# A change to a kernel

A Trainium2 kernel in raw Bass. Each change is traced through the code before it is run; then its result is given, and at the end why.

## The inputs

From the reference program:

~~~python
D_MODEL = 1024
BATCH = 1
SEQ = 512
DEPTH = 1
HEAD_DIM = 64
N_ATTN_HEADS = 8
N_HGRN_HEADS = 8
ATTN_WIDTH = N_ATTN_HEADS * HEAD_DIM
HGRN_WIDTH = N_HGRN_HEADS * HEAD_DIM
MIX_WIDTH = ATTN_WIDTH + HGRN_WIDTH
IN_PROJ_WIDTH = 3 * ATTN_WIDTH + 4 * HGRN_WIDTH
DILATED_CONFIGS = ((128, 1), (512, 4), (2048, 16))
ATTN_BLOCK = 128
HGRN_CHUNK = 32
N_GROUPS = 4
EXPERTS_PER_GROUP = 8
N_EXPERTS = N_GROUPS * EXPERTS_PER_GROUP
EXPERT_TOP_K = 2
D_EXPERT = 512
MOE_BLOCK = 128
EPS = 1e-6
DEPTH_2 = 2
GRID_W = 64
CTX_LEN = 256
N_EVEN = (DEPTH_2 + 1) // 2
N_ODD = DEPTH_2 // 2
D_FF = 4 * D_MODEL
N_MOD = 6
F32 = jnp.float32
MLA_HEADS = 8
MLA_NOPE = 64
MLA_ROPE = 32
MLA_V = 64
MLA_QK = MLA_NOPE + MLA_ROPE
MLA_Q_RANK = 3 * D_MODEL // 8
MLA_KV_RANK = D_MODEL // 4
ROPE_THETA = 10000.0
Q_BLOCK = 128
GLA_HEADS = 4
GLA_DK = 64
GLA_DV = 128
GLA_GATE_RANK = 16
GLA_GATE_NORM = 16.0
GLA_CHUNK = 64
GDN_HEADS = 8
GDN_DK = 64
GDN_DV = 128
GDN_CONV = 3
GDN_CHUNK = 64
def setup_inputs(seed=0):
    out = dict(first_inputs(seed))
    for name, value in second_inputs(seed + 1).items():
        if name != "x":
            out[name + "_2"] = value
    return out
def setup_inputs(seed=0):
    import zlib
    import numpy as np
    out = dict(_drawn_inputs(seed))
    spreads = {}
    factors = {'b_group': 4.838,
     'b_router': 4.939,
     'norm1_w_2': 2.678,
     'mla_q_norm_2': 8.0,
     'mla_w_uq_2': 3.189,
     'mla_kv_norm_2': 8.0,
     'gla_gate_bias_2': 8.0,
     'gla_o_norm_2': 7.632,
     'gdn_o_norm_2': 27.261,
     'norm2_w_2': 5.972}
    for name, (base, spread) in spreads.items():
        noise = np.random.default_rng([zlib.crc32(name.encode()), seed]).standard_normal(out[name].shape)
        drawn = base * np.exp(spread * noise) if base else spread * noise
        out[name] = jnp.asarray(drawn.astype(out[name].dtype))
    for name, factor in factors.items():
        out[name] = (out[name] * factor).astype(out[name].dtype)
    return out
~~~

## The kernel

This version passes the check below. Parts that the changes do not touch are left out, as marked.

~~~python
from contextlib import ExitStack
import numpy as np
import concourse.bass as bass
from concourse import mybir
class Parts:
    pass
P = 128
D = 1024
KT = D // P
S = 512
CTX = 256
TT = S + CTX
BANK = 512
EPS = 1e-6
HEADS = 8
FP = mybir.dt.float32
# ... lines 17 to 50 left out
    mult = ((dist >= 0) & (dist <= 128)) * 1.0 + ((dist >= 0) & (dist % 4 == 0)) + ((dist >= 0) & (dist % 16 == 0))
# ... lines 52 to 58 left out
    cos, sin = np.ones((P, TT)), np.zeros((P, TT))
    rot = np.zeros((P, 32))
# ... lines 61 to 84 left out
def setup(nc, ctx, d):
    E = Parts()
    E.nc, E.d = nc, d
    E.ps = ctx.enter_context(nc.psum_tensor("ps", [P, 8 * BANK], FP))
    E.bank = lambda b, w=BANK, p=P: E.ps[0:p, b * BANK:b * BANK + w]
    E.hT = ctx.enter_context(nc.sbuf_tensor("hT", [P, KT, TT], FP))
    E.aT = ctx.enter_context(nc.sbuf_tensor("aT", [P, KT, TT], FP))
    E.vcol = ctx.enter_context(nc.sbuf_tensor("vcol", [P, 256], FP))
    E.base = ctx.enter_context(nc.sbuf_tensor("base", [P, 3 * P + 32], FP))
    E.ident, E.ones, E.blk64 = (E.base[:, i * P:(i + 1) * P] for i in range(3))
    E.fold = E.base[:, 3 * P:3 * P + 32]
    E.mod = ctx.enter_context(nc.sbuf_tensor("mod", [P, 2, 6 * KT, 2], FP))
    E.nw = ctx.enter_context(nc.sbuf_tensor("norm_weights", [P, 2, 2, KT, 2], FP))
    E.v = lambda name, i: E.vcol[:, VEC_AT[name] + i:VEC_AT[name] + i + 1]
    def sem(name):
        return nc.alloc_semaphore(name=name)
    E.sem = sem
    E.cst = lambda name: d["cst"][:, CST_AT[name][0]:CST_AT[name][0] + CST_AT[name][1]]
    return E
def opening(E, ring):
    nc, d, sem = E.nc, E.d, E.sem
    rows = (P, N_VEC - P)
    base_in, vec_in, ctx_in, x_in = sem("base_loaded"), sem("vec_loaded"), sem("ctx_loaded"), [sem(f"x_loaded{t}") for t in range(4)]
    vec_turned, x_turned, x_act, x_dve, ctx_turned, squared, rooted, diagonal = (sem(f"open_{x}") for x in (
        "vec_turned", "x_turned", "x_act", "x_dve", "ctx_turned", "squared", "rooted", "diagonal"))
    with ExitStack() as c:
        sb = lambda n, s: c.enter_context(nc.sbuf_tensor(n, s, FP))
        vrow, xr, cr, sq = sb("vec_rows", [P, 2, P]), sb("x_rows", [P, 4, D]), sb("ctx_rows", [P, 2, D]), sb("x_squares", [P, 4, D])
        total, rstd, diag = sb("x_total", [P, 4]), sb("x_rstd", [P, 4]), sb("x_diag", [P, 4, P])
# ... lines 114 to 176 left out
def ring_of(E, c, name, ws, slots=2, at_once=True, room=None, early=0):
# ... lines 178 to 181 left out
    G.loaded = [E.sem(f"{name}_w_loaded{i}") for i in range(slots)]
# ... lines 183 to 198 left out
        self.E, self.T = E, T
        self.squared, self.added = E.sem(f"{name}_squared"), E.sem(f"{name}_squares_added")
# ... lines 201 to 206 left out
    def square(self, act, n):
        if n >= 2:
            act.wait_ge(self.added, max(1, n - 2))
        act.activation(self.square_of(self.E, n, self.T), self.E.hT[:, n, 0:self.T], ACT.Square).then_inc(self.squared, 1)
# ... lines 211 to 220 left out
        sb = lambda n: c.enter_context(E.nc.sbuf_tensor(f"{name}_{n}", [P, KT, T], mybir.dt.float32r))
        self.E, self.T, self.scale, self.shift = E, T, scale, shift
        self.segs = [(0, S)] + ([(S, T)] if T > S else [])
        self.high, self.low = sb("x_high"), sb("x_low")
        self.summed, self.rooted, self.scaled, self.x_high, self.x_low = (E.sem(f"{name}_{x}") for x in (
            "summed", "rooted", "scaled", "x_high", "x_low"))
    def sums(self, pe):
        E = self.E
# ... lines 229 to 232 left out
    def root(self, act):
        E, rstd = self.E, Squares.sum_of(self.E, self.T)
        act.preload_act_table_set("natural_log_exp_and_others")
        act.wait_ge(self.summed, 1)
        act.activation(rstd, E.ps[:, 6 * BANK:6 * BANK + self.T], ACT.Ln, scale=1.0 / D, bias=EPS).then_inc(self.rooted, 1)
        act.wait_ge(self.rooted, 1)
        act.activation(rstd, rstd, ACT.Exp, scale=-0.5).then_inc(self.rooted, 1)
# ... lines 240 to 245 left out
        E, rstd, ns = self.E, Squares.sum_of(self.E, self.T), len(self.segs)
# ... lines 247 to 263 left out
    def root(self, act):
        pass
# ... lines 266 to 270 left out
        E = self.E
# ... lines 272 to 280 left out
class NormedTwice(Normed):
    def __init__(self, E, c, name, scale, shift, roots):
        Normed.__init__(self, E, c, name, TT, scale, shift)
        self.roots, self.weights = roots, c.enter_context(E.nc.sbuf_tensor(f"{name}_weights", [P, KT], FP))
# ... lines 285 to 288 left out
        at = lambda k: E.aT[:, k, 0:S]
        self.sums_out, self.log, self.inverse, self.mean, self.root2 = at(5), at(6), at(4), at(3), at(2)
        self.both, self.ctx_root = at(7), E.aT[:, 7, S:TT]
    def sums(self, pe):
        E = self.E
        pe.wait_ge(self.copied, 1)
        for row, bank in ((0, 4), (64, 5)):
            last = pe.matmul(E.bank(bank), E.ones[row:row + 1, :], self.sums_out[row:row + 1, :], start=True, stop=True)
        last.then_inc(self.summed, 1)
    def root(self, act):
        E = self.E
        act.activation(self.sums_out, E.bank(6), ACT.Copy).then_inc(self.copied, 1)
        act.activation(self.ctx_root, E.bank(7, CTX), ACT.Ln, scale=1.0 / D, bias=EPS).then_inc(self.ctx_rooted, 1)
        act.wait_ge(self.ctx_rooted, 1)
        act.activation(self.ctx_root, self.ctx_root, ACT.Exp, scale=-0.5).then_inc(self.ctx_rooted, 1)
        act.wait_ge(self.summed, 1)
        act.activation(self.log, E.bank(4), ACT.Ln, scale=1.0 / D, bias=EPS).then_inc(self.logged, 1)
        act.wait_ge(self.logged, 1)
        act.activation(self.inverse, self.log, ACT.Exp, scale=-1.0).then_inc(self.squared_root, 1)
        act.activation(self.roots, self.log, ACT.Exp, scale=-0.5).then_inc(self.first_root, 1)
        act.wait_ge(self.ratio, 1)
        act.activation(self.root2, self.mean, ACT.Ln, scale=1.0 / D, bias=EPS).then_inc(self.second_log, 1)
        act.wait_ge(self.second_log, 1)
        act.activation(self.root2, self.root2, ACT.Exp, scale=-0.5).then_inc(self.second_root, 1)
# ... lines 313 to 317 left out
        E = self.E
# ... lines 319 to 321 left out
        E = self.E
# ... lines 323 to 337 left out
        E = self.E
# ... lines 339 to 356 left out
        E = self.E
# ... lines 358 to 366 left out
def gemm(E, name, jobs, banks=8, split=None, ahead=None, normed=None, squares=None, then_fetch=None, then=None, stream=None):
    nc, sem = E.nc, E.sem
    full = sem(f"{name}_bank_full")
    ends, at = [], 0
# ... lines 371 to 373 left out
    freed = {"act": sem(f"{name}_act_freed"), "dve": sem(f"{name}_dve_freed")}
    units = [(j, u) for j, job in enumerate(jobs) for u in job["units"]]
# ... lines 376 to 380 left out
    for u, (j, (_, _, _, part)) in enumerate(units):
# ... lines 382 to 390 left out
        slots, loaded = G.slots, G.loaded
# ... lines 392 to 565 left out
def kn(w):
    return w.rearrange("(k p) n -> p k n", p=P)
def feature_unit(E, x, n0, m, t0, t1, who, ev, kt=KT):
# ... lines 569 to 571 left out
def token_unit(E, x, t0, n, who, ev, kt=KT, pick=None):
# ... lines 573 to 580 left out
def act_copy(dst, func=ACT.Copy, scale=1.0):
# ... lines 582 to 584 left out
def norm(E, name, src, dst, kt, width, T, scale, shift=None, segs=None):
    nc, sem = E.nc, E.sem
    segs = segs or [(0, T)]
    parts = [(0, min(T, BANK))] + ([(BANK, T)] if T > BANK else [])
    squared, summed, rooted, scaled = (sem(f"{name}_{x}") for x in ("squared", "summed", "rooted", "scaled"))
    with nc.sbuf_tensor(f"{name}_sq", [P, 2, T], FP) as sq, nc.sbuf_tensor(f"{name}_rstd", [P, T], FP) as rstd, \
# ... lines 591 to 620 left out
def gated_norm(E, name, o, dst, tiles, T, width, summer, scale, gate, gate_T=None):
    nc, sem = E.nc, E.sem
    squared, summed, rooted, scaled = (sem(f"{name}_{x}") for x in ("squared", "summed", "rooted", "scaled"))
    per = -(-T // BANK)
    parts = [(0, min(T, BANK))] + ([(BANK, T)] if T > BANK else [])
    with nc.sbuf_tensor(f"{name}_sq", [P, 2, T], FP) as sq, nc.sbuf_tensor(f"{name}_rstd", [P, tiles, T], FP) as rstd, \
# ... lines 627 to 660 left out
    turned, act_out, dve_out = (E.sem(f"{name}_{x}") for x in ("turned", "act_out", "dve_out"))
# ... lines 662 to 688 left out
        nc, sem = E.nc, E.sem
        self.E = E
# ... lines 691 to 694 left out
        self.loaded = [sem(f"ada_w_loaded{i}") for i in range(2)]
# ... lines 696 to 725 left out
    def copy(self, act, layer):
        act.wait_ge(self.full, self.BATCH * (layer + 1))
        act.activation(self.rows[:], self.E.bank(7), ACT.Copy).then_inc(self.copied, 1)
# ... lines 729 to 734 left out
        E, b0 = self.E, VEC_AT["ada_b_2"] + 48 * layer
# ... lines 736 to 741 left out
        for which, (name, m) in enumerate((("norm1_w_2", 1), ("norm2_w_2", 4))):
# ... lines 743 to 746 left out
    nc, d, sem = E.nc, E.d, E.sem
    hT, aT = E.hT, E.aT
    with ExitStack() as c:
        sb = lambda n, s: c.enter_context(nc.sbuf_tensor(n, s, FP))
        qkv = sb("a_qkv", [P, 12, S])
        qT, kT, V = (qkv[:, 4 * i:4 * i + 4] for i in range(3))
        H = Parts()
        H.q, later = sb("h_q", [P, 4, S]), sb("h_rest", [P, 2, KT * S])
        H.f, H.i, H.gate, H.key = (later[:, i // 2, 4 * S * (i % 2):4 * S * (i % 2 + 1)].rearrange("p (n t) -> p n t", n=4) for i in range(4))
# ... lines 756 to 802 left out
def resid_gemm(E, name, w, x, T, gate, squares=None, then_fetch=None, then=None, ahead=None):
    segs = [(0, S)] + ([(S, T)] if T > S else [])
# ... lines 805 to 811 left out
    gemm(E, name, [dict(w=kn(w[:, g * 512:(g + 1) * 512]),
                        units=[feature_unit(E, x, n * P, P, a, b, "dve", ev(4 * g + n, s, a, b))
                               for n in range(4) for s, (a, b) in enumerate(segs)]) for g in range(2)],
         split=(x, KT, T), squares=squares, then_fetch=then_fetch, then=then, ahead=ahead)
# ... lines 816 to 1139 left out
                def take(j):
                    act.wait_ge(out, j + 1)
                    act.activation(oT[:, j, :], E.bank(bank_o(j)), ACT.Copy).then_inc(taken, 1)
                    act.wait_ge(taken, j + 1)
                    if j >= 2:
                        act.wait_ge(summed, j - 1)
                    act.activation(sq[:, j % 2, :], oT[:, j, :], ACT.Square).then_inc(squared, 1)
                def root(j):
                    act.wait_ge(summed, j + 1)
                    if j >= 2:
                        act.wait_ge(scaled, j - 1)
                    act.activation(rstd[:, j % 2, :], E.bank(j % 2), ACT.Ln, scale=1.0 / 64, bias=EPS).then_inc(rooted, 1)
                    act.wait_ge(rooted, 2 * j + 1)
                    act.activation(rstd[:, j % 2, :], rstd[:, j % 2, :], ACT.Exp, scale=-0.5).then_inc(rooted, 1)
# ... lines 1154 to 1412 left out
def experts(E, R):
# ... lines 1414 to 1416 left out
    with ExitStack() as c:
# ... lines 1418 to 1432 left out
        with nc.Block() as block:
# ... lines 1434 to 1522 left out
            def _(act):
                n_pass = act.value_load(R.passes[0:1, 0:1], min_val=1, max_val=S // SLOTS)
                def take(par, step, bank=4):
                    act.activation(xg[:, par, 2 * step:2 * step + 2, :], E.bank(bank).rearrange("p (k n) -> p k n", k=2),
                                   ACT.Copy, scale=-1.0).then_inc(xg_out, 1)
# ... lines 1528 to 1625 left out
        last_in, last_out, squared, square_in = (sem(f"exp_last_{n}") for n in ("scattered", "added", "squared", "square_in"))
# ... lines 1627 to 1755 left out
def mlp(E, layer, T, W, end, ring, next_weights):
    nc, d, sem = E.nc, E.d, E.sem
    name = f"mlp{layer}"
    segs = [(0, S)] + ([(S, T)] if T > S else [])
    ns = len(segs)
    CW = D_FF // CHUNKS
    HT, ST, NT = CW // P, CW // MW, MW // P
    STEPS = 2 * ST * CHUNKS
    U = NT * ns
    unit = [(n, s, a, b) for n in range(NT) for s, (a, b) in enumerate(segs)]
# ... lines 1766 to 1883 left out
def even_mixer(E, ring, project):
# ... lines 1885 to 1887 left out
    segs = [(0, S), (S, TT)]
    with ExitStack() as c:
        sb = lambda n, s: c.enter_context(nc.sbuf_tensor(n, s, FP))
        early = ring.ring[:].rearrange("p s n -> p (s n)")
        cq, ckv = early[:, 0:3 * TT].rearrange("p (n t) -> p n t", n=3), early[:, 3 * TT:5 * TT].rearrange("p (n t) -> p n t", n=2)
        kpe = sb("kpe", [P, TT])
        gq, gk, gv, gg, glow = sb("gq", [P, 2, TT]), sb("gk", [P, 2, TT]), sb("gv", [P, 6, 512]), sb("gg", [P, 4, TT]), \
            sb("glow", [32, TT])
        X = Parts()
        X.gate_up, X.masks = sb("gla_gate_up", [32, 2, 256]), early[:, 5 * TT:5 * TT + 2 * P].rearrange("p (z n) -> p z n", z=2)
        X.loaded, X.count = sem("even_loaded"), 80
        gate_dram = nc.dram_tensor("gla_gate", [P, 4, TT], FP).ap()
        def fetch(sp):
            sp.dma_start(X.gate_up[:].rearrange("p z n -> p (z n)"), E.cst("sin")[0:32, 0:512]).then_inc(X.loaded, 16)
            sp.wait_ge(X.loaded, 16)
            for z in range(2):
                sp.dma_start(X.gate_up[16 * z:16 * z + 16, z, :], d["gla_gate_up_2"][0, z]).then_inc(X.loaded, 16)
            sp.dma_start(X.masks[:, 0, :], E.cst("fwd64")).then_inc(X.loaded, 16)
            sp.dma_start(X.masks[:, 1, :], E.cst("bwd64")).then_inc(X.loaded, 16)
# ... lines 1907 to 1916 left out
        def low_unit(a, b):
            def ev(eng, ps):
                eng.wait_ge(normed.latent_out, KT)
                eng.tensor_copy(kpe[64:96, a:b], ps[64:96, :])
                return eng.tensor_copy(glow[:, a:b], ps[0:32, :])
            return feature_unit(E, aT, 0, 96, a, b, "dve", ev)
        turns = [turned_unit(E, [gg[:, n, t * P:(t + 1) * P] for n in range(4)], (2, 3), "act" if t % 2 else "dve",
                             (act_copy if t % 2 else dve_copy)(gv[:, t, :])) for t in range(6)]
        gemm(E, "proj2", [
            dict(w=ws[0], units=feats(0, 3, cq)),
            dict(w=ws[1], units=feats(0, 2, ckv)),
            dict(w=ws[2], units=feats(0, 2, gg[:, 0:2])),
            dict(w=ws[3], units=feats(0, 2, gg[:, 2:4])),
            dict(w=ws[4], units=feats(0, 2, gq, scale=0.125)),
            dict(w=ws[5], units=feats(0, 2, gk) + turns),
        ] + [dict(w=ws[6 + h], units=feats(0, 2, gg[:, 2 * h:2 * h + 2], func=ACT.Silu)) for h in range(2)] + [
            dict(w=ws[8], second=(64, kn(w[:, 640:672])), width=96, units=[low_unit(a, b) for a, b in segs]),
# ... lines 1934 to 1942 stand in the diff
    units = [(j, i, h2, 0 if i < 4 else S) for j in range(4) for i in range(6) for h2 in range(2)]
    n = len(units)
    scored, maxed, exped, inverted, divided, turned, evac_a, evac_v, summed, latent_out, ctx_out = (sem(f"mla_{x}") for x in (
        "scored", "maxed", "exped", "inverted", "divided", "turned", "evac_act", "evac_dve", "summed", "latent_out", "ctx_out"))
    with ExitStack() as c:
        sb = lambda nm, s: c.enter_context(nc.sbuf_tensor(nm, s, FP))
# ... lines 1949 to 1952 left out
        with nc.Block() as block:
# ... lines 1954 to 1957 left out
            def _(pe):
                def scores(u):
# ... lines 1960 to 1966 left out
                    last.then_inc(scored, 1)
# ... lines 1968 to 1997 left out
            def _(act):
# ... lines 1999 to 2004 left out
                def take(u):
                    act.wait_ge(turned, u + 1)
                    if u >= 4:
                        act.wait_ge(summed, u // 2 - 1)
                    L = min(BANK, length(u))
                    act.activation(pT[:, u // 2 % 2, u % 2, 0:L], E.bank(4, L), ACT.Copy).then_inc(evac_a, 1)
# ... lines 2011 to 2026 left out
            def _(dve):
                def largest(u):
                    dve.wait_ge(scored, u + 1)
                    dve.tensor_reduce(neg[:, u:u + 1], score(u, length(u)), AX.X, ALU.max, negate=True).then_inc(maxed, 1)
# ... lines 2031 to 2033 left out
                def take(u):
                    dve.wait_ge(turned, u + 1)
                    if u >= 4:
                        dve.wait_ge(summed, u // 2 - 1)
                    if length(u) > BANK:
                        dve.tensor_copy(pT[:, u // 2 % 2, u % 2, BANK:TT], E.bank(5, TT - BANK)).then_inc(evac_v, 1)
                    else:
                        dve.sem_inc(evac_v, 1)
                for t in range(n + 3):
# ... lines 2043 to 2046 left out
                    if t >= 3:
                        take(t - 3)
# ... lines 2049 to 2053 left out
                    pool.tensor_tensor(p, p, inv[:, u:u + 1].to_broadcast([P, length(u)]), ALU.mult).then_inc(divided, 1)
GLA_C = 64
NCH = TT // GLA_C
# ... lines 2057 to 2063 stand in the diff
    pair_of = lambda i: (ORDER[i] // 2, ORDER[i] % 2)
    segs = [(0, S), (S, TT)]
    own = E.aT[:].rearrange("p k t -> p (k t)")
    St = own.rearrange("p (q s v) -> p q s v", q=4, v=P)
    sq, rstd = lambda n: E.aT[:, n, :], lambda n: E.aT[:, 5 + n, :]
    wide = lambda b: E.ps[:, b * BANK:b * BANK + TT]
    with ExitStack() as c:
# ... lines 2071 to 2077 stand in the diff
        reset = early[:, 0:TT]
        AT = lgB[:].rearrange("p a b t -> p (a b t)")[:, 0:16 * P].rearrange("p (u h i z t) -> p u h i z t", u=2, h=2, i=2, z=2)
        oT = gg
# ... lines 2081 to 2090 stand in the diff
        after_turn = lambda i: range(4 * i + 3, 4 * i + 4)
        pairs = [(j, g) for j in range(2) for g in range(3)]
        n = len(pairs)
        by_dve = lambda f: f >= NQ and (f - NQ) % 2 == 1
        acts_upto = lambda f: sum(not by_dve(x) for x in range(f + 1))
# ... lines 2096 to 2098 left out
        chunk_of = lambda z, step: (step + 8 if step < 4 else step - 4) if z == 0 else 11 - step
        place = lambda z, t: (t if z == 0 else 3 - t) if t < 4 else (t - 4 if z == 0 else 5 - t)
        with nc.Block() as block:
# ... lines 2102 to 2110 stand in the diff
                    if i >= 2:
                        pe.wait_ge(key_act, i - 1)
                        pe.wait_ge(key_dve, i - 1)
                    z, j = pair_of(i)
                    b = 3 + 2 * i if i < 2 else 3
                    for s, (t0, t1) in enumerate(segs):
                        last = pe.matmul(E.bank(b + s, t1 - t0), X.gate_up[:, z, j * P:(j + 1) * P], glow[:, t0:t1], start=True, stop=True)
                    last.then_inc(logit, 1)
                def sums(x, first, count, parts):
                    for k in range(count):
                        pe.wait_ge(squared, first + k + 1)
                        for bank, a, b in parts:
                            last = pe.matmul(E.bank(bank, b - a), E.ones, sq(first + k)[:, a:b], start=(k == 0), stop=(k == count - 1))
                    last.then_inc(summed, 1)
                def fillers(fs):
# ... lines 2126 to 2135 stand in the diff
                            if dves_upto(f - 3):
# ... lines 2137 to 2143 stand in the diff
                                                 start=(k == 0), stop=(k == 1))
                        last.then_inc(unit, 1)
                def turn_keys(i):
                    pe.wait_ge(key_mul, i + 1)
                    pe.wait_ge(biased, min(4, i + 2))
# ... lines 2149 to 2151 left out
                def gain(i):
# ... lines 2153 to 2159 left out
                    else:
                        pe.wait_ge(states, i)
                    def part(r, t, at):
# ... lines 2163 to 2176 left out
                def scores(u):
                    j, g = pairs[u]
                    pe.wait_ge(in_mul, 4 * (j + 1))
                    if u >= 2:
                        pe.wait_ge(masked, 2 * (u - 1))
                    elif u == 1:
                        pe.wait_ge(unit_act, acts_upto(len(fill) - 1))
                        pe.wait_ge(unit_dve, dves_upto(len(fill) - 1))
                    for i in range(2):
                        t = 2 * g + i
                        for z in range(2):
                            for h2 in range(2):
                                lo, at = 64 * h2, (2 * i + z) * P
# ... lines 2190 to 2192 left out
                def outputs(u):
                    j, g = pairs[u]
                    o = lambda h2: E.bank(bank_o(u, h2), 2 * P)
                    pe.wait_ge(masked, 2 * (u + 1))
                    pe.wait_ge(states, 2 * j + 2)
                    if u >= 2:
                        pe.wait_ge(taken, 2 * (u - 1))
                    else:
                        pe.wait_ge(states, 4)
# ... lines 2202 to 2216 left out
                pe.wait_ge(X.loaded, X.count)
                logits(0)
                logits(1)
                sums(cq, 0, 3, [(0, 0, S), (1, S, TT)])
                sums(ckv, 3, 2, [(2, 0, S), (7, S, TT)])
# ... lines 2222 to 2228 left out
                fillers(range(16, len(fill)))
                scores(0)
# ... lines 2231 to 2236 stand in the diff
                def bias(i):
                    act.wait_ge(logit, i + 1)
                    act.activation(lg(i), wide(3 + 2 * i if i < 2 else 3), ACT.Identity, bias=E.v("gla_gate_bias_2", ORDER[i])).then_inc(biased, 1)
                def softplus(i):
# ... lines 2241 to 2243 left out
                    act.activation(B(i), B(i), ACT.Ln, bias=1.0).then_inc(logged, 1)
                def copy_units(fs):
                    for f in fs:
                        if by_dve(f):
                            continue
# ... lines 2249 to 2255 stand in the diff
                for m in range(5):
                    act.activation(sq(m), cq[:, m, :] if m < 3 else ckv[:, m - 3, :], ACT.Square).then_inc(squared, 1)
                act.preload_act_table_set("natural_log_exp_and_others")
                bias(0)
                bias(1)
                act.wait_ge(summed, 1)
                act.activation(rstd(0), wide(0), ACT.Ln, scale=1.0 / 384, bias=EPS).then_inc(rooted, 1)
# ... lines 2263 to 2289 left out
                for u, (j, g) in enumerate(pairs):
                    act.wait_ge(out, u + 1)
                    for h2 in range(2):
                        act.activation(oT[:, 2 * j + h2, 2 * g * P:(2 * g + 2) * P], E.bank(bank_o(u, h2), 2 * P), ACT.Copy).then_inc(taken, 1)
            @block.vector
            def _(dve):
# ... lines 2296 to 2322 left out
                def copy_units(fs):
                    for f in fs:
                        if by_dve(f):
                            dve.wait_ge(unit, f + 1)
                            dve.tensor_copy(V[:, fill[f][1] // P, :], E.bank(f % 3)).then_inc(unit_dve, 1)
                def gained(i, step):
                    z, odd, p = pair_of(i)[0], step % 2, (step % 4 if step < 4 else step - 4) // 2
                    r = odd if z == 0 else 1 - odd
                    at = (7 * BANK + 256 * r if step < 4 else (5 + r) * BANK) + P * p
                    return E.ps[:, at:at + P]
                def state(i):
# ... lines 2334 to 2336 left out
                    dve.tensor_copy(St[:, q, 0, :], gained(i, 0)).then_inc(state_steps, 1)
                    for step in range(1, NCH - 1):
                        dve.wait_ge(state_steps, (NCH - 2) * i + step)
                        ch = chunk_of(z, step)
                        ins = dve.scalar_tensor_tensor(out=St[:, q, step, :], in0=St[:, q, step - 1, :], scalar=dec[:, q, ch:ch + 1],
                                                       in1=gained(i, step), op0=ALU.mult, op1=ALU.add)
                        ins.then_inc(state_steps, 1) if step < NCH - 2 else ins.then_inc(states, 1)
# ... lines 2344 to 2349 left out
                for i in range(4):
                    q, (z, j) = ORDER[i], pair_of(i)
                    dve.wait_ge(key_exp, i + 1)
                    dve.tensor_tensor(lg(i), lg(i), gk[:, j, :], ALU.mult).then_inc(key_mul, 1)
# ... lines 2354 to 2360 left out
                        negate(i + 2)
                    if i == 3:
# ... lines 2363 to 2368 stand in the diff
                        dve.wait_ge(out, u - 1)
                    for h2 in range(2):
# ... lines 2371 to 2403 stand in the diff
                def sums(k):
                    pe.wait_ge(squared, k + 1)
                    if k >= 2:
                        pe.wait_ge(logged, k - 1)
                    for a, b in segs:
# ... lines 2409 to 2501 stand in the diff
def odd_mixer(E, ring, conv_room, project):
    nc, d, sem = E.nc, E.d, E.sem
    w = d["gdn_w_in_2"][0]
    gate_dram = nc.dram_tensor("gdn_gate", [P, KT, S], FP).ap()
    with ExitStack() as c:
        sb = lambda n, s: c.enter_context(nc.sbuf_tensor(n, s, FP))
# ... lines 2508 to 2515 left out
        own = E.aT[:].rearrange("p k t -> p (k t)")
# ... lines 2517 to 2550 left out
class ChunkGates:
# ... lines 2552 to 2573 left out
    def logits(self, pe):
# ... lines 2575 to 2581 left out
        for i in range(2):
            for g in range(2):
                for z in range(2):
                    heads = self.rows[:, i, 8 * z + 4 * g:8 * z + 4 * g + 4].rearrange("o (j a) -> o a j", j=2)
# ... lines 2586 to 2619 left out
    def inputs(self, dve):
# ... lines 2621 to 2623 left out
        for z in range(2):
            ins = dve.tensor_tensor(self.x.rearrange("p s (z n) -> p s z n", z=2)[:, :, z], self.raw[:, :, z, 0, :],
# ... lines 2626 to 2650 left out
def short_conv(E, w, q, k, vc, xh, xl, ring, own, gates, constants):
# ... lines 2652 to 2654 left out
    items = [(piece(q[:, p, :]), S, 64.0) for p in range(4)] + [(k[:, :, p % 2, p // 2, :], TT, 1.0) for p in range(4)]
    sq, rstd = ([own[:, at + TT * i:at + TT * i + TT] for i in range(2)] for at in (3072, 3072 + 2 * TT))
    squared, summed, rooted, used, turned, keys_out = (sem(f"l2_{x}") for x in ("squared", "summed", "rooted", "used", "turned", "keys_out"))
    loaded, ring = ring.loaded, ring.ring[:].rearrange("p s (k n) -> p s k n", k=KT)
    with ExitStack() as c:
# ... lines 2660 to 2666 left out
        with nc.Block() as block:
# ... lines 2668 to 2711 left out
            def _(act):
                def square(e):
                    x_, T, _ = items[e]
                    if e >= 2:
                        act.wait_ge(summed, e - 1)
                    act.activation(piece(sq[e % 2][:, 0:T]), x_, ACT.Square).then_inc(squared, 1)
                def root(e):
                    _, T, scale = items[e]
                    act.preload_act_table_set("natural_log_exp_and_others")
                    act.wait_ge(summed, e + 1)
                    if e >= 2:
                        act.wait_ge(used, e - 1)
                    act.activation(rstd[e % 2][:, 0:T], E.ps[:, 6 * BANK:6 * BANK + T], ACT.Ln, scale=scale, bias=scale * EPS).then_inc(rooted, 1)
                    act.wait_ge(rooted, 2 * e + 1)
                    act.activation(rstd[e % 2][:, 0:T], rstd[e % 2][:, 0:T], ACT.Exp, scale=-0.5).then_inc(rooted, 1)
# ... lines 2727 to 2824 left out
def delta(E, G, O, room, more, gate_dram, project, constants):
    nc, d, sem = E.nc, E.d, E.sem
    with ExitStack() as c:
# ... lines 2828 to 2834 left out
        for p in range(2):
            b = {}
            for i, n in enumerate(names):
                at = 6 * p + i
# ... lines 2839 to 2862 left out
        uu, ws, vna, vnv, ds, st, sg, oo, oadd, gate_in, os_, squared, rooted, normed_p, normed_v, turned = (sem(f"delta_{n}") for n in (
# ... lines 2864 to 2875 left out
        def norm_by(eng, s, c_):
            at = 8 * (s - 8) + 4 * c_
# ... lines 2878 to 3087 left out
                def take(u, l):
                    b = B[u % 2]
                    after(act, m, u, l, 5)
                    after(act, t, u, l, 5)
                    act.activation(both(b["M"]), region(u, 0), ACT.Copy).then_inc(mc[u % 2], 1)
                    act.activation(both(b["T"]), region(u, 1), ACT.Copy).then_inc(tc[u % 2], 1)
# ... lines 3094 to 3293 left out
                def key(u, dst, by, who):
                    for z in range(2):
                        last = tt_(zja(B[u % 2][dst])[:, z], G.kt[:, chunk_at(z, u)],
                                   by[:, u, 4 * z:4 * z + 4].rearrange("p (a j) -> p j a", a=2).unsqueeze(3).to_broadcast([P, 2, 2, 64]))
                    last.then_inc(who[u % 2], 1)
# ... lines 3299 to 3412 left out
~~~

## The check

Each version is built for the chip and then run in the instruction-level simulator with its race detector on. The run must end, and the outputs must be finite and agree with the reference within bounds. A version can fail by a data race, a semaphore race, a deadlock, NaN or inf, wrong values, a read of memory that it has not written, or a refusal by the build. The simulator fills memory that was never written with NaN and refuses most reads of bytes that still belong to an earlier tile.

## Change 1, to the kernel above

~~~diff
--- before.py
+++ after.py
@@ -1934,9 +1934,9 @@
         ], ahead=ring, normed=normed, then_fetch=fetch)
         ahead.close()
         qh, V, X.ukv = sb("mla_q", [P, HEADS, TT]), sb("mla_v", [P, 6, 512]), sb("mla_ukv", [P, 2, HEADS * P])
-        gla_and_queries(E, X, cq, ckv, gq, gk, gv, gg, glow, qh, V, gate_dram)
+        gla_and_queries(E, X, cq, ckv, kpe, gq, gk, gv, gg, glow, qh, V, gate_dram)
         kh = sb("mla_k", [P, HEADS, TT])
-        keys_and_gates(E, X, ckv, kpe, qh, kh, gg, gate_dram)
+        keys_and_gates(E, X, ckv, kpe, kh, gg, gate_dram)
         mla_units(E, qh, kh, V, project)
 def mla_units(E, qh, kh, V, project):
     nc, sem = E.nc, E.sem
@@ -2057,7 +2057,7 @@
 QK = 96
 def step_of(z, ch):
     return (ch + 4 if ch < 8 else ch - 8) if z == 0 else 11 - ch
-def gla_and_queries(E, X, cq, ckv, gq, gk, gv, gg, glow, qh, V, gate_dram):
+def gla_and_queries(E, X, cq, ckv, kpe, gq, gk, gv, gg, glow, qh, V, gate_dram):
     nc, d, sem = E.nc, E.d, E.sem
     C = GLA_C
     ORDER = (0, 2, 1, 3)
@@ -2071,7 +2071,10 @@
         sb = lambda n, s: c.enter_context(nc.sbuf_tensor(n, s, FP))
         dec = sb("gla_dec", [P, 4, NCH])
         lgB, qd, ki = sb("gla_lgB", [P, 2, 2, TT]), sb("gla_qd", [P, 4, TT]), sb("gla_ki", [P, 4, TT])
-        uq = sb("mla_uq", [P, 3, HEADS * QK])
+        uq, trig, rot = sb("mla_uq", [P, 3, HEADS * P]), sb("trig", [P, S]), sb("rot", [P, 32])
+        part = lgB[:].rearrange("p a b t -> p (a b t)")[:, 16 * P:16 * P + 2 * S].rearrange("p (i t) -> p i t", i=2)
+        heads = uq[:].rearrange("p k (h x) -> p (k h) x", x=P)
+        ropes = [kpe[64:96, 0:S]] + [qh[64:96, h, 0:S] for h in range(HEADS)]
         lg, B = (lambda i: lgB[:, 0, i % 2, :]), (lambda i: lgB[:, 1, i % 2, :])
         chunks = lambda t: t.rearrange("p (c t) -> p c t", t=C)
         early = V[:].rearrange("p t n -> p (t n)")
@@ -2081,10 +2084,11 @@
         keys = gg[:].rearrange("p q t -> p (q t)").rearrange("p (i n) -> p i n", n=512)
         (reset_in, w_in, stored, squared, summed, rooted, scaled, logit, biased, negated, exped, logged, sigmoid, cum, ends, expo, key_exp, dec_exp,
          in_exp, key_mul, in_mul, key_turned, key_act, key_dve, half_gains, gains, state_steps, states, unit, unit_act, unit_dve,
-         scored, masked, out, taken, rest) = (sem(f"gla_{n}") for n in (
+         scored, masked, out, taken, rest, uq_in, rotated, trig_in, swapped, with_sin, with_cos, roped) = (sem(f"gla_{n}") for n in (
              "reset_in", "w_in", "gates_stored", "squared", "summed", "rooted", "scaled", "logit", "biased", "negated", "exped", "logged", "sigmoid", "cum", "ends",
              "expo", "key_exp", "dec_exp", "in_exp", "key_mul", "in_mul", "key_turned", "key_act", "key_dve", "half_gains", "gains",
-             "state_steps", "states", "unit", "unit_act", "unit_dve", "scored", "masked", "out", "taken", "rest"))
+             "state_steps", "states", "unit", "unit_act", "unit_dve", "scored", "masked", "out", "taken", "rest",
+             "uq_in", "uq_rotated", "trig_in", "kpe_swapped", "with_sin", "with_cos", "roped"))
         fill = [(h, a, b) for h in range(HEADS) for a, b in segs] + [(None, t * P, t * P + P) for t in range(6)]
         NQ = 2 * HEADS
         before_turn = lambda i: range(4 * i, 4 * i + 3)
@@ -2102,9 +2106,14 @@
             @block.sync
             def _(sp):
                 sp.dma_start(reset, E.cst("reset64")).then_inc(reset_in, 16)
-                sp.dma_start(uq[:], kn(d["mla_w_uq_2"][0])).then_inc(w_in, 16)
+                for k in range(3):
+                    sp.dma_start(uq[:, k, :].rearrange("p (h x) -> p h x", x=P)[:, :, 0:QK],
+                                 d["mla_w_uq_2"][0][k * P:(k + 1) * P, :].rearrange("p (h x) -> p h x", x=QK)).then_inc(uq_in, 16)
                 sp.dma_start(gate_dram, gg[:]).then_inc(stored, 16)
                 sp.dma_start(X.ukv[:], kn(d["mla_w_ukv_2"][0])).then_inc(w_in, 16)
+                sp.dma_start(trig[64:96, :], E.cst("cos")[64:96, 0:S]).then_inc(trig_in, 16)
+                sp.dma_start(trig[96:128, :], E.cst("sin")[64:96, 0:S]).then_inc(trig_in, 16)
+                sp.dma_start(rot[64:96, :], E.cst("rot")[64:96, :]).then_inc(trig_in, 16)
             @block.tensor
             def _(pe):
                 def logits(i):
@@ -2126,10 +2135,12 @@
                     for f in fs:
                         h, a, b = fill[f]
                         if f == 0:
-                            pe.wait_ge(w_in, 32)
+                            pe.wait_ge(uq_in, 48)
+                            pe.wait_ge(rotated, 2)
                             pe.wait_ge(scaled, 3)
                             pe.wait_ge(rooted, 4)
                         if f == NQ:
+                            pe.wait_ge(w_in, 16)
                             pe.wait_ge(scaled, 5)
                         if f >= 3:
                             pe.wait_ge(unit_act, acts_upto(f - 3))
@@ -2137,7 +2148,7 @@
                                 pe.wait_ge(unit_dve, dves_upto(f - 3))
                         if h is not None:
                             for k in range(3):
-                                last = pe.matmul(E.bank(f % 3, b - a, QK), uq[:, k, QK * h:QK * (h + 1)], cq[:, k, a:b], start=(k == 0), stop=(k == 2))
+                                last = pe.matmul(E.bank(f % 3, b - a), uq[:, k, P * h:P * (h + 1)], cq[:, k, a:b], start=(k == 0), stop=(k == 2))
                         else:
                             for k in range(2):
                                 last = pe.matmul(E.bank(f % 3), ckv[:, k, a:b], X.ukv[:, k, :].rearrange("p (h x) -> p h x", x=P)[:, :, 64:128],
@@ -2231,6 +2242,11 @@
                 for u in range(n):
                     if u + 1 < n:
                         scores(u + 1)
+                    if u == 0:
+                        pe.wait_ge(trig_in, 48)
+                        pe.matmul(E.ps[96:128, 2 * BANK:3 * BANK], rot[64:96, :], kpe[64:96, 0:S], start=True, stop=True).then_inc(swapped, 1)
+                    if u == 1:
+                        pe.wait_ge(with_sin, 1)
                     outputs(u)
             @block.scalar
             def _(act):
@@ -2249,7 +2265,7 @@
                         h, a, b = fill[f]
                         act.wait_ge(unit, f + 1)
                         if h is not None:
-                            ins = act.activation(qh[0:QK, h, a:b], E.bank(f % 3, b - a, QK), ACT.Copy, scale=QK ** -0.5)
+                            ins = act.activation(qh[:, h, a:b], E.bank(f % 3, b - a), ACT.Copy, scale=QK ** -0.5)
                         else:
                             ins = act.activation(V[:, a // P, :], E.bank(f % 3), ACT.Copy)
                         ins.then_inc(unit_act, 1)
@@ -2363,6 +2379,20 @@
                         copy_units(range(16, 18))
                     state(i)
                 copy_units(range(18, len(fill)))
+                def sines(i):
+                    if i >= 2:
+                        dve.wait_ge(roped, i - 1)
+                    if i == 0:
+                        dve.wait_ge(swapped, 1)
+                        dve.wait_ge(trig_in, 48)
+                        dve.tensor_tensor(part[64:96, 0, :], E.ps[96:128, 2 * BANK:3 * BANK], trig[96:128, :], ALU.mult).then_inc(with_sin, 1)
+                    else:
+                        dve.wait_ge(unit_act, acts_upto(2 * (i - 1)))
+                        dve.tensor_tensor(part[64:96, i % 2, :], qh[96:128, i - 1, 0:S], trig[96:128, :], ALU.mult).then_inc(with_sin, 1)
+                def rope(i):
+                    dve.wait_ge(with_sin, i + 1)
+                    dve.wait_ge(with_cos, i + 1)
+                    dve.tensor_tensor(ropes[i], ropes[i], part[64:96, i % 2, :], ALU.add).then_inc(roped, 1)
                 for u in range(n):
                     dve.wait_ge(scored, u + 1)
                     if u >= 2:
@@ -2371,33 +2401,54 @@
                         dve.tensor_tensor(AT[:, u % 2, h2].rearrange("p i z t -> p i (z t)"),
                                           X.masks[:].rearrange("p z t -> p (z t)").unsqueeze(1).to_broadcast([P, 2, 2 * P]),
                                           E.bank(bank_s(u, h2)).rearrange("p (i n) -> p i n", i=2), ALU.mult).then_inc(masked, 1)
+                    if u == 0:
+                        sines(0)
+                    elif u < n - 1:
+                        if u == 1:
+                            rope(0)
+                        for i in (2 * u - 1, 2 * u):
+                            sines(i)
+                        for i in (2 * u - 1, 2 * u):
+                            rope(i)
             @block.gpsimd
             def _(pool):
+                pool.wait_ge(uq_in, 48)
+                part_of = lambda at: heads[:, :, at:at + 32].rearrange("p m (a f) -> p m a f", a=2)
+                pool.tensor_scalar(part_of(96)[:, :, :, 0:8], part_of(64)[:, :, :, 8:16], -1.0, None, ALU.mult).then_inc(rotated, 1)
+                pool.tensor_copy(part_of(96)[:, :, :, 8:16], part_of(64)[:, :, :, 0:8]).then_inc(rotated, 1)
                 for i in range(4):
                     q, j = ORDER[i], pair_of(i)[1]
                     pool.wait_ge(in_exp, 2 * i + 1)
                     pool.tensor_tensor(ki[:, q, :], ki[:, q, :], gk[:, j, :], ALU.mult).then_inc(in_mul, 1)
                     pool.wait_ge(in_exp, 2 * i + 2)
                     pool.tensor_tensor(qd[:, q, :], qd[:, q, :], gq[:, j, :], ALU.mult).then_inc(in_mul, 1)
-def keys_and_gates(E, X, ckv, kpe, qh, kh, oT, gate_dram):
-    nc, d, sem = E.nc, E.d, E.sem
+                pool.wait_ge(trig_in, 48)
+                pool.wait_ge(swapped, 1)
+                for i, x in enumerate(ropes):
+                    if i:
+                        pool.wait_ge(unit_act, acts_upto(2 * (i - 1)))
+                    pool.tensor_tensor(x, x, trig[64:96, :], ALU.mult).then_inc(with_cos, 1)
+def keys_and_gates(E, X, ckv, kpe, kh, oT, gate_dram):
+    nc, sem = E.nc, E.sem
     segs = [(0, S), (S, TT)]
     sq, rstd, dst = (lambda k: E.aT[:, 6 + k % 2, :]), (lambda k: E.aT[:, k, :]), (lambda k: E.aT[:, 4 + k, :])
     wide = lambda k: E.ps[:, 2 * (k % 2) * BANK:2 * (k % 2) * BANK + TT]
-    units = [(h, a, b) for h in range(HEADS) for a, b in segs]
+    units = [(hp, a, b) for hp in range(HEADS // 2) for a, b in segs]
+    weights = X.ukv[:].rearrange("p k (h x) -> p k h x", x=P)
+    by_act = lambda u: u % 2 == 1
     with ExitStack() as c:
-        sb = lambda n, s: c.enter_context(nc.sbuf_tensor(n, s, FP))
-        cos, sin, rot, part = sb("cos", [P, S]), sb("sin", [P, S]), sb("rot", [P, 32]), sb("rope_part", [P, 2, S])
-        gg = sb("gla_gate_back", [P, 4, TT])
-        gated, gate_in, loaded, squared, summed, logged, rooted, scaled, unit, unit_out, swapped, partner, owned, done = (sem(f"kag_{n}") for n in (
-            "gated", "gate_in", "loaded", "squared", "summed", "logged", "rooted", "scaled", "unit", "unit_out", "swapped", "partner", "own", "done"))
-        items = [kpe[64:96, 0:S]] + [qh[64:96, h, 0:S] for h in range(HEADS)]
+        gg = c.enter_context(nc.sbuf_tensor("gla_gate_back", [P, 4, TT], FP))
+        gate_in, squared, summed, logged, rooted, scaled, unit, out_act, out_dve = (sem(f"kag_{n}") for n in (
+            "gate_in", "squared", "summed", "logged", "rooted", "scaled", "unit", "out_act", "out_dve"))
+        def take(eng, u, copy, freed):
+            hp, a, b = units[u]
+            eng.wait_ge(unit, u + 1)
+            for h2 in range(2):
+                last = copy(kh[0:64, 2 * hp + h2, a:b], E.ps[64 * h2:64 * h2 + 64, (4 + u % 4) * BANK:(4 + u % 4) * BANK + b - a])
+            last.then_inc(freed, 1)
         with nc.Block() as block:
             @block.sync
             def _(sp):
-                sp.dma_start(cos[64:96, :], E.cst("cos")[64:96, 0:S]).then_inc(loaded, 16)
-                sp.dma_start(sin[64:96, :], E.cst("sin")[64:96, 0:S]).then_inc(loaded, 16)
-                sp.dma_start(rot[64:96, :], E.cst("rot")[64:96, :]).then_inc(loaded, 16)
                 sp.dma_start(gg[:], gate_dram).then_inc(gate_in, 16)
             @block.tensor
             def _(pe):
@@ -2409,93 +2460,71 @@
                         last = pe.matmul(wide(k)[:, a:b], E.ones, sq(k)[:, a:b], start=True, stop=True)
                     last.then_inc(summed, 1)
                 def key(u):
-                    h, a, b = units[u]
-                    if u >= 3:
-                        pe.wait_ge(unit_out, u - 2)
+                    hp, a, b = units[u]
+                    if u >= 4:
+                        pe.wait_ge(out_act if by_act(u) else out_dve, (u - 4) // 2 + 1)
                     for k in range(2):
-                        last = pe.matmul(E.bank(4 + u % 3, b - a, 64), X.ukv[:, k, P * h:P * h + 64], ckv[:, k, a:b], start=(k == 0), stop=(k == 1))
+                        last = pe.matmul(E.bank(4 + u % 4, b - a), weights[:, k, 2 * hp:2 * hp + 2, 0:64], ckv[:, k, a:b], start=(k == 0), stop=(k == 1))
                     last.then_inc(unit, 1)
-                def swap(i):
-                    if i == 0:
-                        pe.wait_ge(loaded, 48)
-                    else:
-                        pe.wait_ge(partner, i)
-                    pe.matmul(E.ps[64:96, 7 * BANK:8 * BANK], rot[64:96, :], items[i], start=True, stop=True).then_inc(swapped, 1)
-                for u in range(2):
-                    key(u)
+                key(0)
                 sums(0)
+                key(1)
                 sums(1)
-                for u in range(2, 6):
+                for u in range(2, 4):
                     key(u)
                 sums(2)
+                key(4)
                 sums(3)
-                swap(0)
-                for u in range(6, 16):
+                for u in range(5, 8):
                     key(u)
-                    if u - 5 < len(items):
-                        swap(u - 5)
             @block.scalar
             def _(act):
-                for k in range(4):
+                copy = lambda out, ps: act.activation(out, ps, ACT.Copy)
+                def square(k):
                     if k >= 2:
                         act.wait_ge(summed, k - 1)
                     act.activation(sq(k), oT[:, k, :], ACT.Square).then_inc(squared, 1)
-                    if k >= 1:
-                        act.wait_ge(summed, k)
-                        act.activation(rstd(k - 1), wide(k - 1), ACT.Ln, scale=1.0 / P, bias=EPS).then_inc(logged, 1)
-                act.wait_ge(summed, 4)
-                act.activation(rstd(3), wide(3), ACT.Ln, scale=1.0 / P, bias=EPS).then_inc(logged, 1)
-                for k in range(4):
+                def log(k):
+                    act.wait_ge(summed, k + 1)
+                    act.activation(rstd(k), wide(k), ACT.Ln, scale=1.0 / P, bias=EPS).then_inc(logged, 1)
+                def root(k):
                     act.wait_ge(logged, k + 1)
                     act.activation(rstd(k), rstd(k), ACT.Exp, scale=-0.5).then_inc(rooted, 1)
-                act.wait_ge(done, 1)
-                for h in range(HEADS):
+                def rope_rows(h):
                     act.activation(kh[64:96, h, :], kpe[64:96, :], ACT.Copy)
+                square(0)
+                square(1)
+                rope_rows(0)
+                log(0)
+                square(2)
+                root(0)
+                take(act, 1, copy, out_act)
+                log(1)
+                square(3)
+                root(1)
+                for k in (2, 3):
+                    rope_rows(k - 1)
+                    log(k)
+                    root(k)
+                    take(act, 2 * k - 1, copy, out_act)
+                for h in range(3, HEADS):
+                    rope_rows(h)
+                take(act, 7, copy, out_act)
             @block.vector
             def _(dve):
-                def key(u):
-                    h, a, b = units[u]
-                    dve.wait_ge(unit, u + 1)
-                    dve.tensor_copy(kh[0:64, h, a:b], E.bank(4 + u % 3, b - a, 64)).then_inc(unit_out, 1)
-                def turned(i):
-                    dve.wait_ge(swapped, i + 1)
-                    if i >= 2:
-                        dve.wait_ge(done, i - 1)
-                    dve.tensor_tensor(part[64:96, i % 2, :], sin[64:96, :], E.ps[64:96, 7 * BANK:8 * BANK], ALU.mult).then_inc(partner, 1)
-                    dve.wait_ge(owned, i + 1)
-                    dve.wait_ge(partner, i + 1)
-                    dve.tensor_tensor(items[i], items[i], part[64:96, i % 2, :], ALU.add).then_inc(done, 1)
                 def scale(k):
                     dve.wait_ge(rooted, k + 1)
                     dve.scalar_tensor_tensor(out=dst(k), in0=oT[:, k, :], scalar=E.v("gla_o_norm_2", 0), in1=rstd(k), op0=ALU.mult,
                                              op1=ALU.mult).then_inc(scaled, 1)
-                dve.wait_ge(loaded, 48)
-                for u in range(6):
-                    key(u)
-                turned(0)
                 for k in range(4):
-                    key(6 + k)
+                    take(dve, 2 * k, dve.tensor_copy, out_dve)
                     scale(k)
-                    turned(k + 1)
-                for u in range(10, 16):
-                    key(u)
-                    if u - 5 < len(items):
-                        turned(u - 5)
             @block.gpsimd
             def _(pool):
-                pool.wait_ge(loaded, 48)
-                for i, x in enumerate(items):
-                    pool.wait_ge(swapped, i + 1)
-                    if i >= 2:
-                        pool.wait_ge(gated, min(4, i - 1))
-                    pool.tensor_tensor(x, x, cos[64:96, :], ALU.mult).then_inc(owned, 1)
-                    if 1 <= i <= 4:
-                        k = i - 1
-                        if k == 0:
-                            pool.wait_ge(gate_in, 16)
-                        pool.wait_ge(scaled, k + 1)
-                        pool.wait_ge(owned, i + 1)
-                        pool.tensor_tensor(dst(k), dst(k), gg[:, k, :], ALU.mult).then_inc(gated, 1)
+                pool.wait_ge(gate_in, 16)
+                for k in range(4):
+                    pool.wait_ge(scaled, k + 1)
+                    pool.tensor_tensor(dst(k), dst(k), gg[:, k, :], ALU.mult)
 def odd_weights(E):
     w = E.d["gdn_w_in_2"][0]
     return [kn(w[:, a:a + 256]) for a in range(2048, 3072, 256)] + [kn(w[:, 3072:3104])]
~~~

### Trace

1. The diff, hunk by hunk.
- `even_mixer`: passes `kpe` to `gla_and_queries`, drops `qh` from `keys_and_gates`.
- `gla_and_queries` tiles: `uq` grows to [P,3,1024]; adds `trig` [P,512], `rot` [P,32], and views `part` (in `lgB`), `heads`, `ropes`.
- Seven semaphores are added.
- Sync: three strided `uq` loads on `uq_in`, three loads on `trig_in`; `w_in` now counts only `ukv`.
- PE: new waits, 128-row query matmuls in banks 0..2, a `kpe` swap in bank 2 rows 96:128, and a `with_sin` wait.
- ACT: copies 128 rows to `qh`. DVE: `sines`, `rope`. Pool: rotated weight columns and cosine products.
- `keys_and_gates`: rope is removed, keys go two heads at a time in banks 4..7, and ACT and DVE share the copies.

2. Space. `uq` adds 3072 B, `trig` 2048 and `rot` 128, together 5248 B. Visible residents during GLA:
- `hT`, `aT` 49152; `vcol`, `base`, `mod`, `nw` 3712; `kpe` 3072; `gq`, `gk` 12288; `gv`, `gg` 24576; `glow` 3072; `gate_up` 2048: 97920.
- `qh` 24576, `V` 12288, `ukv` 8192: 142976.
- `dec` 192, `lgB`, `qd`, `ki`, `uq` 49152, `trig` and `rot` 2176: 194496.
- The ring must hold 5·768+256 = 4096 floats. At 16384 B the sum is 210880, against about 212,800 after the descriptor scratch.

That fits by about 1,900 B. The ring's true size and other residents are in lines left out, so this stays a risk, not a finding.

3. Weights. Each `uq` DMA writes columns 0:96 of every 128-column head, destination and source both [128,8,96]. Pool waits `uq_in` 48, the sum of all three loads. It fills 96:128 from 64:96 in two 16-column halves: first 8 = minus the later 8, last 8 = the earlier 8. The views are [P,24,2,8], and reads and writes are disjoint. PE waits `rotated` 2, so every column of `uq[:, k, P*h:P*(h+1)]` is written before f=0. Whether this equals the `rot` constant rests on lines left out; the 2-axis, 8-frequency shape is consistent with it.

4. `w_in`: only `ukv` increments it now, by 16. The printed wait is `pe.wait_ge(w_in, 16)` at `f == NQ`, before the first `ukv` read. No printed wait for 32 survives.

5. Query rows. Out is bank f%3, [128,512] or [128,256]; ACT copies all rows to `qh[:, h, a:b]`. Rows 96:128 hold the rotated query with the same scale. Head h, segment 0 is f = 2h, and `acts_upto(2*(i-1))` gives 1 for i=1, 3 for i=2, 15 for i=8, matching ropes[i] = head i-1.

6. Does `part` collide with `AT`? `lgB` has 3072 floats; `AT` has 0:2048 and `part` 2048:3072. No overlap. `B(1)` and `B(3)` occupy 2304:3072, though, which `AT` never touched. Can `sines(0)` overwrite `B(3)` early? DVE has by then run `state(3)`, and it waits `swapped`; PE reaches the swap after `scores(1)`, which waits for every unit copy by ACT. ACT's order between its last reads of `B(3)` and those copies is in the lines left out. The printed lines establish no race.

7. Swap and bank 2. `scores(1)` waits `unit_act` and `unit_dve` for all fill units, so bank 2's old data is copied before the swap. K=32 at partition 64 and output at 96 are legal tile positions. DVE reads the bank, then increments `with_sin`; PE waits for 1 before `outputs(1)`. But `scores(2)` and `outputs(0)` may be issued before that wait: do they use bank 2? `bank_s` and `bank_o` are left out. `scores(1)` needs the fill banks free while `outputs` waits on `states`, which fits bank 2 belonging to `outputs(1)`; not established as a fault.

8. Rope loop, n=6.
- u=0: `sines(0)`, slot 0.
- u=1: `rope(0)`, then `sines(1)` slot 1, `sines(2)` slot 0 after `roped` 1, then ropes 1, 2.
- u=2: `sines(3)` waits `roped` 2, `sines(4)` waits 3; both already reached.
- u=4: i = 7, 8 waiting 6 and 7. All nine are covered; u=5 adds none.

`rope(i)` waits `with_sin` i+1 and `with_cos` i+1. Pool writes `kpe` only after `swapped`, hence after PE's read. Pool writes rows 64:96 while DVE reads 96:128, so these are disjoint.

Each DVE instruction with two SBUF inputs starts both in one quadrant (96/96 or 64/64), as the Trainium skill's Vector page asks. DVE has at most one PSUM input.

9. Could this cycle? PE's `with_sin` wait needs DVE u=0, which needs `scored` 1 and `swapped`; PE issued both beforehand. DVE at u=1 needs `with_cos` 1 from Pool, after its eight `in_mul` products, whose printed waits are `in_exp` only. Pool's new opening wait is on a sync DMA without waits. No cycle appears.

10. `keys_and_gates` on PE: key0, sums0, key1, sums1, key2, key3, sums2, key4, sums3, key5..7. Reuse waits: u=4 `out_dve` 1 (unit 0), u=5 `out_act` 1 (unit 1), u=6 `out_dve` 2, u=7 `out_act` 2. Even units go to DVE, odd to ACT: exact. A unit's two copies share a single increment on the last; the Trainium skill states strict FIFO for both engines' queues.

ACT: `log(0)` needs sums0; `take(1)` needs key1; `log(2)` needs sums2 with `squared` 3 and `logged` 1; `log(3)` needs key4, which needs DVE's `take(0)`; `take(7)` needs key7, freed by `take(3)`. Every wait is satisfied.

11. Aliases there. `dst(2)` is `aT` 6, also `sq(2)`; `scale(2)` waits `rooted` 3, behind `log(2)` and `summed` 3. `dst(3)` is `aT` 7, behind `summed` 4. `sums(2)` reuses banks 0, 1 after `logged` 1. Pool's gate product waits `gate_in` 16 and `scaled` k+1. Removed waits `gated`, `done`, `owned` guarded rope work now in the earlier block.

12. Operands. `weights[:, k, 2*hp:2*hp+2, 0:64]` gives 128 stationary columns, head 2hp in rows 0:64 and 2hp+1 in 64:128, as `take` reads them. ACT copies Ropes rows 64:96 for each of eight heads (0; 1, 2; 3..7), after the earlier block has finished `kpe`.

13. Weighing. No printed line gives a fault. The riskiest new access is `part` over the old `B(3)`, closed only in part by the `unit_act` wait in `scores(1)`; next are the bank 2 swap, bounded by `pe.wait_ge(with_sin, 1)`, and the tight space sum. The forecast is a pass, with a race as the likeliest miss.

Verdict before the run: it passes the check (chance of passing: 72 in 100).

### Result

The version was refused by the build.

~~~text
AssertionError: matmul: the stationary operand (lhsT) lowers to [[2048, 128], [128, 2], [1, 64]], which must be a [K, M] pattern with exactly one free dimension (got 3 dims including the partition dim); slice or rearrange lhsT so its free dims merge (the compiler back end: "RHS AP can only have one free dimension")
  line 1939, in even_mixer: keys_and_gates(E, X, ckv, kpe, kh, gg, gate_dram)
  line 2453, in keys_and_gates: @block.tensor
  line 2469, in _: key(0)
  line 2467, in key: last = pe.matmul(E.bank(4 + u % 4, b - a), weights[:, k, 2 * hp:2 * hp + 2, 0:64], ckv[:, k, a:b], start=(k == 0), stop=(k == 1))
~~~

## Trying a fix

The build refuses the stationary operand of `key(0)`: `weights[:, k, 2 * hp:2 * hp + 2, 0:64]`. Its pattern is partition step 2048, then 2 heads stepping 128, then 64 unit-step elements. Each head owns 128 columns of `X.ukv` and only the first 64 are key weights, so the two head blocks are not adjacent and the free dims cannot merge. The paired-head line of `keys_and_gates` set this off; the old `P * h:P * h + 64` was one run. A repair can give each matmul 64 contiguous columns yet keep both heads in one bank, at rows 0:64 and 64:128, for `take`. Two accumulation groups, one per `h2`, do that without repacking `X.ukv`, whose value columns are read strided as a moving operand.

~~~diff
--- before.py
+++ after.py
@@ -2464,6 +2464,9 @@
                     if u >= 4:
                         pe.wait_ge(out_act if by_act(u) else out_dve, (u - 4) // 2 + 1)
-                    for k in range(2):
-                        last = pe.matmul(E.bank(4 + u % 4, b - a), weights[:, k, 2 * hp:2 * hp + 2, 0:64], ckv[:, k, a:b], start=(k == 0), stop=(k == 1))
+                    at = (4 + u % 4) * BANK
+                    for h2 in range(2):
+                        for k in range(2):
+                            last = pe.matmul(E.ps[64 * h2:64 * h2 + 64, at:at + b - a], weights[:, k, 2 * hp + h2, 0:64], ckv[:, k, a:b],
+                                             start=(k == 0), stop=(k == 1))
                     last.then_inc(unit, 1)
                 key(0)
~~~

Each stationary operand is now [128, 64] with one free dimension. The groups write separate quadrants of the bank, so the second `start=True` leaves the first group's sums alone. The last of four in-order matmuls raises `unit` once, so all counts stand. A 64-column output at partition 64 is a legal tile position. What remains is what the refusal hid: the bank 2 swap, `part` over the old `B(3)`, and space in later blocks. A pass is more likely than not. Chance of passing: 76 in 100.

The patched version failed with a data race.

~~~text
RaceCondition: Serialization hazard (Pool instruction with Q7 core 4 reading SBUF partitions 64-79 then Pool instruction with Q7 core 0 reading SBUF partitions 64-79): the earlier instruction is Pool instruction #101 and engine Pool is only synchronized with Pool instructions through #97 when the current instruction issues; two Q7 cores both reading, or both writing, the same 16 SBUF partitions at the same time can corrupt data and hang the Pool engine (seen on trn2 hardware). Make the Pool engine wait for the earlier instruction's completion before it issues the current one.
Earlier instruction:
I-7601 :  PL TensorTensor wait:S[gla_in_exp]>=8 out=[dt.float32@gla_qd_set+2304:[[3072, 128], [1, 768]]] in=[dt.float32@gla_qd_set+2304:[[3072, 128], [1, 768]], dt.float32@gq_set+768:[[1536, 128], [1, 768]]] op=AluOpType.mult  update:S[gla_in_mul]++1
Current instruction:
[cut]
~~~

### A second try, on top of the first

The first fault is gone: the build accepts the keys, and a race that the refusal hid now shows. The earlier instruction is the last Pool product, `qd` at `i == 3` (`gla_qd_set+2304`, `gq_set+768`), waiting `in_exp` 8 and raising `in_mul`. It starts at partition 0, so core 4 holds 64-79. The current instruction is cut; it is likely the first product over `ropes`, `kpe[64:96, 0:S]`, where core 0 holds 64-79. `trig_in` and `swapped` say nothing of product #101; PE's `in_mul` waits before the swap, visibly 4, explain synchronization only through #97. The repair must wait for all of Pool's earlier products: two for each of four `i`, so `in_mul` 8. The nine products in `ropes` share one start, and no other printed Pool sequence in these blocks changes start unsynchronized.

~~~diff
--- before.py
+++ after.py
@@ -2423,4 +2423,5 @@
                     pool.wait_ge(in_exp, 2 * i + 2)
                     pool.tensor_tensor(qd[:, q, :], qd[:, q, :], gq[:, j, :], ALU.mult).then_inc(in_mul, 1)
+                pool.wait_ge(in_mul, 8)
                 pool.wait_ge(trig_in, 48)
                 pool.wait_ge(swapped, 1)
~~~

`in_mul` ends at exactly 8, all from Pool itself, so the wait covers #101 and cannot add a cycle: the products ahead of it wait for `in_exp` only. DVE's last `rope` waits `with_cos` 9 before its block ends, which also covers the return to partition 0 in `keys_and_gates`. Still open are bank 2 against the left-out `bank_s` and `bank_o`, `part` over `B(3)`, and the later blocks. A pass is likely, a further race the main risk. Chance of passing: 77 in 100.

The patched version passed the check.

The pass confirms that both patches together clear the check; neither start-partition order nor the two groups per bank was run on a chip. The patch cures both faults: the `in_mul` 8 wait holds back the cosine products until all eight earlier products are complete, the last four of which, #98 to #101, were not yet waited for. The second instruction of the message is cut; that it was the first cosine product is inferred from the printed code, and the pass fits it. It gives up the one-matmul head pair, four 64-column matmuls per unit instead of two of 128, and any overlap of those Pool products across cores.

## Why change 1 failed

The build's rule decides the first fault: outside the DoubleRow modes, a stationary operand has exactly one free dimension once the free dims that can merge have merged. The starting kernel kept it with one slice per head. The second rule is that a Pool instruction's cores count from the operand's start partition, and program order does not hold one core for another, as the Trainium skill's GPSIMD page says of consecutive instructions. Before the change, the cosine products stood in a later block, with `owned` and `gated` waits around each change of start.

On a chip. The build refuses this version, so no program exists and nothing reaches a chip.

The trace in hindsight. Step 12 went wrong. It counted "128 stationary columns" and checked which head lands in which rows, and took a correct count for a legal operand; it never wrote out steps and counts. The printed code gave a cue: the key and query weights of the starting kernel are single slices, `X.ukv[:, k, P * h:P * h + 64]` and `uq[:, k, QK * h:QK * (h + 1)]`, while the view with a gap, `[:, :, 64:128]`, stands in the moving place.

Steps 8, 9 and 11 missed the Pool order. Step 8 compared Pool's rows with DVE's, step 9 looked at Pool's waits only for a cycle, and step 11 let `gated` and `owned` go as rope guards. The old lines `pool.wait_ge(owned, i + 1)` and `pool.wait_ge(gated, min(4, i - 1))` also separated products starting at partition 64 from products starting at 0. That pairing now stood in `gla_and_queries` without a wait for the last four of the products that start at 0.

Step 13's "No printed line gives a fault" is therefore false: the printed line in `key` gave the one that the build refused.

Step 6 is incomplete too. `B(2)` is elements 1536:2304 of `lgB`, so `part` at 2048:3072 covers its tail as well as all of `B(1)` and `B(3)`. The patched version kept this overlap and the bank 2 swap, and its run reported no race on either.

To carry over. When a change batches heads into one matmul, write the stationary operand as [step, count] pairs and check that its free dimensions merge into one; a gap that passes in the moving operand can be refused in lhsT. When it moves Pool work, list the start partitions of its operands and of those of every earlier Pool instruction whose completion is not yet waited for, and wait for completion where the starts put different cores on the same partitions.
